# A change to a kernel

A Trainium2 kernel in Tile. Each change is traced through the code before it is run; then its result is given, and at the end why.

## The inputs

From the reference program:

~~~python
D_MODEL = 1024
BATCH = 1
SEQ = 512
DEPTH = 1
ATTN_HEAD_DIM = 64
ATTN_Q_HEADS = 16
ATTN_KV_HEADS = 2
ATTN_GROUP = ATTN_Q_HEADS // ATTN_KV_HEADS
ATTN_WIDTH = ATTN_Q_HEADS * ATTN_HEAD_DIM
ATTN_KV_WIDTH = ATTN_KV_HEADS * ATTN_HEAD_DIM
WINDOW = 128
ATTN_BLOCK = 128
HGRN_EXPAND = 128
HGRN_HEADS = D_MODEL // HGRN_EXPAND
HGRN_K = HGRN_EXPAND
HGRN_V = D_MODEL // HGRN_HEADS
HGRN_KEY_WIDTH = HGRN_HEADS * HGRN_K
HGRN_WIDTH = HGRN_HEADS * HGRN_V
CHUNK = 64
FFN_HIDDEN = -(-(8 * D_MODEL) // (3 * 256)) * 256
EPS = 1e-6
NEG_INF = -1e30
IN_SPLITS = (ATTN_WIDTH, ATTN_KV_WIDTH, ATTN_KV_WIDTH,
             HGRN_KEY_WIDTH, HGRN_KEY_WIDTH, HGRN_WIDTH, HGRN_WIDTH,
             D_MODEL, D_MODEL)
IN_WIDTH = sum(IN_SPLITS)
kernel_name = "hybrid_swa_sink_hgrn2_gated_block"
_drawn_inputs = setup_inputs
def setup_inputs(seed: int = 0) -> dict:
    key = jax.random.key(seed)
    ks = jax.random.split(key, 20)
    D, F = D_MODEL, FFN_HIDDEN
    nrm = lambda k, shape, fan_in: jax.random.normal(k, shape, jnp.float32) * fan_in ** -0.5
    gain = lambda k, shape: 1.0 + 0.05 * jax.random.normal(k, shape, jnp.float32)
    return {
        "x": jax.random.normal(ks[0], (BATCH, SEQ, D), jnp.float32),
        "norm_mix_g": gain(ks[1], (DEPTH, D)),
        "w_in": nrm(ks[2], (DEPTH, D, IN_WIDTH), D),
        "b_in": 0.01 * jax.random.normal(ks[3], (DEPTH, IN_WIDTH), jnp.float32),
        "attn_sinks": 0.5 * jax.random.normal(ks[4], (DEPTH, ATTN_Q_HEADS), jnp.float32),
        "hgrn_lb_logits": gain(ks[5], (DEPTH + 1, HGRN_KEY_WIDTH)),
        "hgrn_norm_g": gain(ks[6], (DEPTH, HGRN_WIDTH)),
        "w_branch_attn": nrm(ks[7], (DEPTH, ATTN_WIDTH, D), ATTN_WIDTH),
        "w_branch_hgrn": nrm(ks[8], (DEPTH, HGRN_WIDTH, D), HGRN_WIDTH),
        "w_out": nrm(ks[9], (DEPTH, D, D), D),
        "norm_ffn_g": gain(ks[10], (DEPTH, D)),
        "w_ffn_gate": nrm(ks[11], (DEPTH, D, F), D),
        "w_ffn_up": nrm(ks[12], (DEPTH, D, F), D),
        "w_ffn_down": nrm(ks[13], (DEPTH, F, D), F),
        "norm_final_g": gain(ks[14], (D,)),
    }
def setup_inputs(seed=0):
    import zlib
    import numpy as np
    out = dict(_drawn_inputs(seed))
    spreads = {}
    factors = {'b_in': 5.456, 'attn_sinks': 8.0, 'hgrn_lb_logits': 8.0, 'hgrn_norm_g': 3.5}
    for name, (base, spread) in spreads.items():
        noise = np.random.default_rng([zlib.crc32(name.encode()), seed]).standard_normal(out[name].shape)
        drawn = base * np.exp(spread * noise) if base else spread * noise
        out[name] = __import__('jax').numpy.asarray(drawn.astype(out[name].dtype))
    for name, factor in factors.items():
        out[name] = (out[name] * factor).astype(out[name].dtype)
    return out
~~~

## The kernel

This version passes the check below.

~~~python
from contextlib import ExitStack
import concourse.bass as bass
import concourse.tile as tile
from concourse import mybir
from concourse._compat import with_exitstack
from concourse.masks import make_identity
F32 = mybir.dt.float32
F32R = mybir.dt.float32r
U32 = mybir.dt.uint32
AF = mybir.ActivationFunctionType
ALU = mybir.AluOpType
AX = mybir.AxisListType
P = 128
S = 512
NT = S // P
D = 1024
KD = D // P
HID = 2816
NF = HID // P
EPS = 1e-6
NEG = -1e30
C_K, C_V, C_HQ, C_HF, C_HI, C_HG, C_GA, C_GB = (
    1024, 1152, 1280, 2304, 3328, 4352, 5376, 6400)
TAIL_F = 4
WARM = 28
AHEAD = 2
class Weights:
    def __init__(self, nc, pool, units):
        self.nc, self.pool = nc, pool
        self.units = units
        self.raw = {}
        self.grans = []
        for u, (kind, *_rest) in enumerate(units):
            self.grans += [(u, kind, 0), (u, kind, 1)]
        self.ready = {}
        self.done = 0
        self.pos = 0
    def load(self, u):
        if u >= len(self.units) or u in self.raw:
            return
        kind, w, c0 = self.units[u]
        t = self.pool.tile([P, 2048], F32, tag="raw", bufs=2, name=f"raw{u}")
        if kind == "f":
            self.nc.sync.dma_start(
                t.rearrange("p (f n) -> p f n", f=2),
                w[c0 * P:(c0 + 2) * P, :].rearrange("(f p) n -> p f n", p=P))
        else:
            self.nc.sync.dma_start(
                t.rearrange("p (k n) -> p k n", k=KD),
                w[:, c0:c0 + 256].rearrange("(k p) n -> p k n", p=P))
        self.raw[u] = t
    def load_half(self, u, half):
        kind, w, c0 = self.units[u]
        if u not in self.raw:
            self.raw[u] = self.pool.tile([P, 2048], F32, tag="raw", bufs=2, name=f"raw{u}")
        self.nc.sync.dma_start(
            self.raw[u].rearrange("p (k n) -> p k n", k=KD)[:, :, half * P:half * P + P],
            w[:, c0 + half * P:c0 + half * P + P].rearrange("(k p) n -> p k n", p=P))
    def split(self, i, pool=None, bufs=3, high=None, low=None):
        u, kind, half = self.grans[i]
        self.load(u)
        if u:
            self.load(u + 1)
        nc, raw = self.nc, self.raw[u]
        if kind == "c":
            src = raw.rearrange("p (k n) -> p k n", k=KD)[:, :, half * P:(half + 1) * P]
            shape = dict(k=KD)
        else:
            n = 256 if kind == "k" else 1024
            src = raw[:, half * 1024:(half + 1) * 1024].rearrange("p (k n) -> p k n", n=n)
            shape = dict(n=n)
        pool = pool or self.pool
        h = pool.tile([P, 1024], F32R, tag="wh", bufs=bufs, name=f"wh{i}")
        l = pool.tile([P, 1024], F32R, tag="wl", bufs=bufs, name=f"wl{i}")
        hv = h.rearrange("p (k n) -> p k n", **shape)
        lv = l.rearrange("p (k n) -> p k n", **shape)
        if high is None:
            nc.scalar.activation(hv, src, AF.Copy)
        else:
            high.tensor_copy(hv, src)
        (low or nc.vector).tensor_tensor(lv, src, hv.bitcast(F32), ALU.subtract)
        self.ready[i] = (hv, lv)
        self.done = i + 1
    def get(self, limit=None):
        i = self.pos
        self.pos += 1
        last = min(i + AHEAD, len(self.grans) - 1 if limit is None else limit)
        while self.done <= last:
            self.split(self.done)
        return self.ready.pop(i)
@with_exitstack
def block_kernel(ctx: ExitStack, tc: tile.TileContext, x, norm_mix_g, w_in, b_in,
                 attn_sinks, hgrn_lb_logits, hgrn_norm_g, w_branch_attn, w_branch_hgrn,
                 w_out, norm_ffn_g, w_ffn_gate, w_ffn_up, w_ffn_down, norm_final_g, out):
    nc = tc.nc
    dve, pool_e, pe = nc.vector, nc.gpsimd, nc.tensor
    tables = dict(last=None)
    def act(out_, in_, func, **kw):
        if func not in (AF.Sigmoid, AF.Exp, AF.Ln):
            return nc.scalar.activation(out_, in_, func, **kw)
        if tables["last"] is None:
            ins = nc.scalar.activation(out_, in_, func, **kw)
        else:
            with tc.issue_after(tables["last"]):
                ins = nc.scalar.activation(out_, in_, func, **kw)
        tables["last"] = getattr(ins, "ins", ins)
        return ins
    tt, stt = dve.tensor_tensor, dve.scalar_tensor_tensor
    x2, out2 = x[0], out[0]
    w_in, w_ba, w_bh, w_out = w_in[0], w_branch_attn[0], w_branch_hgrn[0], w_out[0]
    w_g, w_u, w_d = w_ffn_gate[0], w_ffn_up[0], w_ffn_down[0]
    def newpool(name, side, space=None):
        kw = dict(space=space) if space is not None else {}
        kw["reuse_waits"] = "tile"
        return tc.alloc_tile_pool(name=name, bufs=1, side=side, **kw)
    units = [("c", w_in, C_K), ("c", w_in, 0)]
    for p in range(1, 4):
        units += [("c", w_in, 256 * p), ("c", w_in, C_GA + 256 * (p - 1))]
    units += [("c", w_in, C_GA + 768)]
    for p in range(4):
        units += [("k", w_in, C_HI + 256 * p), ("c", w_in, C_HF + 256 * p),
                  ("c", w_in, C_HQ + 256 * p), ("c", w_in, C_HG + 256 * p)]
    for p in range(4):
        units += [("c", w_ba, 256 * p)]
    for p in range(4):
        units += [("c", w_in, C_GB + 256 * p), ("c", w_bh, 256 * p)]
    units += [("k", w_out, 256 * p) for p in range(4)]
    for p in range(NF // 2):
        units += [("c", w_g, 256 * p), ("c", w_u, 256 * p)]
    units += [("f", w_d, 2 * p) for p in range(NF // 2)]
    cst = newpool("cst", "left")
    wpool = newpool("w", "left")
    upool = newpool("u", "left")
    W = Weights(nc, wpool, units)
    ident = cst.tile([P, P], F32, name="ident")
    make_identity(nc, ident)
    ones = cst.tile([P, P], F32, name="ones")
    dve.memset(ones, 1.0)
    neghalf = cst.tile([P, 16], F32, name="neghalf")
    dve.memset(neghalf, -0.5)
    low = cst.tile([P, P], F32, name="low")
    pool_e.affine_select(low, ones, pattern=[[-1, P]], compare_op=ALU.is_ge, fill=0.0,
                         base=0, channel_multiplier=1)
    up = cst.tile([P, P], F32, name="up")
    pool_e.affine_select(up, ones, pattern=[[1, P]], compare_op=ALU.is_ge, fill=0.0,
                         base=0, channel_multiplier=-1)
    reset = cst.tile([P, S], F32, name="reset")
    dve.memset(reset, 1.0)
    dve.memset(reset.rearrange("p (a b) -> p a b", b=64)[:, :, 0:1], 0.0)
    low_m = low.bitcast(U32).unsqueeze(1).broadcast_to([P, NT, P])
    up_m = up.bitcast(U32).unsqueeze(1).broadcast_to([P, NT, P])
    spool = newpool("start", "right")
    psum = newpool("ps", "left", bass.MemoryType.PSUM)
    def ps1(shape, name):
        return psum.tile(shape, F32, tag="s1", bufs=3, name=name)
    def ps2(shape, name):
        return psum.tile(shape, F32, tag="s2", bufs=1, name=name)
    def psb(shape, name):
        return psum.tile(shape, F32, tag="big", bufs=3, name=name)
    xt = spool.tile([P, NT, D], F32, name="xt")
    rows = spool.tile([90, P], F32, name="rows")
    grow = spool.tile([8, P], F32, name="grow")
    def asrows(v):
        return v.rearrange("a (r c) -> (a r) c", c=P)
    def load_x(t):
        nc.sync.dma_start(xt[:, t, :], x2[t * P:(t + 1) * P, :])
    nc.scalar.dma_start(grow, asrows(norm_mix_g))
    load_x(0)
    load_x(1)
    W.load_half(0, 0)
    load_x(2)
    W.load_half(0, 1)
    load_x(3)
    W.load_half(1, 0)
    W.load_half(1, 1)
    nc.sync.dma_start(rows[0:58, :], asrows(b_in))
    nc.sync.dma_start(rows[58:66, :], asrows(norm_ffn_g))
    nc.sync.dma_start(rows[66:74, :], asrows(hgrn_norm_g))
    nc.sync.dma_start(rows[74:90, :], asrows(hgrn_lb_logits))
    sinks = cst.tile([P, 16], F32, name="sinks")
    nc.sync.dma_start(sinks, attn_sinks.broadcast_to([P, 16]))
    hib = cst.tile([P, D], F32, name="hib")
    nc.sync.dma_start(hib, b_in[0:1, C_HI:C_HI + D].broadcast_to([P, D]))
    pg = psb([P, P], "pg")
    for _ in range(WARM):
        pe.transpose(pg, ident, ident)
    prm = cst.tile([P, 90], F32, name="prm")
    g_mix = cst.tile([P, 8], F32, name="g_mix")
    uh = upool.tile([P, KD, S], F32R, name="uh")
    ul = upool.tile([P, KD, S], F32R, name="ul")
    def rms_scale(dst, ssq, n, tmp):
        dve.tensor_scalar(tmp, ssq, 1.0 / n, EPS, ALU.mult, ALU.add)
        pool_e.tensor_tensor(dst, tmp, neghalf[:, 0:tmp.shape[-1]], ALU.pow)
    def row_broadcast(dst, col, sp):
        diag = sp.tile([P, NT, P], F32, tag="diag", name="diag")
        for t in range(NT):
            dve.tensor_scalar(diag[:, t, :], ident, col[:, t:t + 1], None, ALU.mult)
        ps = ps1([P, S], "ps_bc")
        pe.matmul(ps, ones, diag.rearrange("p t c -> p (t c)"), start=True, stop=True)
        dve.tensor_copy(dst, ps)
    ssq = spool.tile([P, NT], F32, name="ssq")
    rstd = spool.tile([P, NT], F32, name="rstd")
    def normalize(t):
        junk = spool.tile([P, D], F32, tag="junk", bufs=2, name="junk")
        act(junk, xt[:, t, :], AF.Square, accum_out=ssq[:, t:t + 1])
        rms_scale(rstd[:, t:t + 1], ssq[:, t:t + 1], D, ssq[:, t:t + 1])
        dve.tensor_scalar(xt[:, t, :], xt[:, t, :], rstd[:, t:t + 1], None, ALU.mult)
    def transposed(half):
        xa = ps2([P, 4, 256], "xa")
        xb = [ps1([P, 2, 256], "xb") for _ in range(2)]
        views = [xa[:, j, :] for j in range(4)]
        views += [xb[j // 2][:, j % 2, :] for j in range(4)]
        for t2 in range(2):
            t = 2 * half + t2
            if half == 0:
                normalize(t)
            for j in range(KD):
                pe.transpose(views[j][:, t2 * P:t2 * P + P], xt[:, t, j * P:(j + 1) * P],
                             ident)
        return views
    def split_u(half, views):
        hs = slice(half * 256, half * 256 + 256)
        for j in range(KD):
            act(uh[:, j, hs], views[j], AF.Copy, scale=g_mix[:, j:j + 1])
            stt(ul[:, j, hs], views[j], g_mix[:, j:j + 1], uh.bitcast(F32)[:, j, hs],
                ALU.mult, ALU.subtract)
    def project_half(ps, w, half):
        (wh, wl), hs = w, slice(half * 256, half * 256 + 256)
        for k in range(KD):
            pe.matmul(ps[:, hs], wh[:, k, :], uh[:, k, hs], start=k == 0, stop=False)
            pe.matmul(ps[:, hs], wh[:, k, :], ul[:, k, hs], start=False, stop=False)
        for k in range(KD):
            pe.matmul(ps[:, hs], wl[:, k, :], uh[:, k, hs], start=False, stop=k == KD - 1)
    pe.transpose(pg[:, 0:8], grow, ident[0:8, 0:8])
    act(g_mix, pg[:, 0:8], AF.Copy)
    views = transposed(0)
    W.split(0)
    split_u(0, views)
    W.split(1, high=dve, low=pool_e)
    for t in (2, 3):
        normalize(t)
    views = transposed(1)
    psk, psv0 = psb([P, S], "ps_k"), psb([P, S], "ps_v")
    w0, w1 = W.get(limit=1), W.get(limit=1)
    project_half(psk, w0, 0)
    project_half(psv0, w1, 0)
    split_u(1, views)
    W.split(2, low=pool_e)
    w2 = W.get(limit=2)
    psq0 = psb([P, S], "ps_q0")
    project_half(psq0, w2, 0)
    project_half(psk, w0, 1)
    project_half(psv0, w1, 1)
    project_half(psq0, w2, 1)
    pp = ps1([P, 90], "pp")
    pe.transpose(pp, rows, ident[0:90, 0:90])
    dve.tensor_copy(prm, pp)
    g_ffn, g_hn, lg0, lg1 = prm[:, 58:66], prm[:, 66:74], prm[:, 74:82], prm[:, 82:90]
    sink8 = cst.tile([P, 16], F32, name="sink8")
    dve.tensor_scalar(sink8, sinks, 8.0, None, ALU.mult)
    spool.release()
    gpool = newpool("gates", "left")
    ypool = newpool("y", "right")
    h1 = newpool("h1", "right")
    ap = newpool("attn", "right")
    m1 = gpool.tile([P, KD, S], F32, name="m1")
    yh = ypool.tile([P, KD, S], F32R, tag="h", name="yh")
    yl = ypool.tile([P, KD, S], F32R, tag="l", name="yl")
    lb = cst.tile([P, 8], F32, name="lb")
    omlb = cst.tile([P, 8], F32, name="omlb")
    nhfb = cst.tile([P, 8], F32, name="nhfb")
    def lower_bounds():
        lmx = h1.tile([P, 8], F32, name="lmx")
        le = h1.tile([P, 16], F32, name="le")
        lsum = h1.tile([P, 8], F32, name="lsum")
        tt(lmx, lg0, lg1, ALU.max)
        tt(le[:, 0:8], lg0, lmx, ALU.subtract)
        tt(le[:, 8:16], lg1, lmx, ALU.subtract)
        act(le, le, AF.Exp)
        tt(lsum, le[:, 0:8], le[:, 8:16], ALU.add)
        dve.reciprocal(lsum, lsum)
        tt(lb, le[:, 0:8], lsum, ALU.mult)
        dve.tensor_scalar(omlb, lb, -1.0, 1.0, ALU.mult, ALU.add)
        dve.tensor_scalar(nhfb, prm[:, C_HF // P:C_HF // P + 8], -1.0, None, ALU.mult)
    def bias(col):
        return prm[:, col // P:col // P + 1]
    def mm3(ps, wh, wl, ah, al):
        for k in range(KD):
            pe.matmul(ps, wh[:, k, :], ah[:, k, :], start=k == 0, stop=False)
            pe.matmul(ps, wh[:, k, :], al[:, k, :], start=False, stop=False)
            pe.matmul(ps, wl[:, k, :], ah[:, k, :], start=False, stop=k == KD - 1)
            if k in (2, 5):
                yield
    def mm3n(ps, ah, al, t, wh, wl, k0, first, last):
        ts = slice(t * P, (t + 1) * P)
        for k in range(4):
            pe.matmul(ps, ah[:, k0 + k, ts], wh[:, k, :], start=first and k == 0, stop=False)
            pe.matmul(ps, ah[:, k0 + k, ts], wl[:, k, :], start=False, stop=False)
            pe.matmul(ps, al[:, k0 + k, ts], wh[:, k, :], start=False,
                      stop=last and k == 3)
    def project(evac, ah=uh, al=ul):
        wh, wl = W.get()
        ps = psb([P, S], "ps_big")
        yield from mm3(ps, wh, wl, ah, al)
        evac(ps)
        yield
    khh = [ap.tile([P, S], F32R, name=f"khh{g}") for g in range(2)]
    kll = [ap.tile([P, S], F32R, name=f"kll{g}") for g in range(2)]
    vhl = [ap.tile([P, NT, P], F32R, name=f"vhl{g}") for g in range(2)]
    bk = bias(C_K)
    for g in range(2):
        gs = slice(g * 64, g * 64 + 64)
        for half in range(2):
            hs = slice(half * 64, half * 64 + 64)
            act(khh[g][hs], psk[gs], AF.Identity, bias=bk[gs])
        for half in range(2):
            stt(kll[g][half * 64:half * 64 + 64], psk[gs], bk[gs], khh[g].bitcast(F32)[gs],
                ALU.add, ALU.subtract)
    vT = ap.tile([P, 2, S], F32, tag="yq", bufs=1, name="vT")[:, 0, :]
    act(vT, psv0, AF.Identity, bias=bias(C_V))
    def values():
        psv = ps1([P, NT, P], "psv")
        for n in range(NT):
            pe.transpose(psv[:, n, :], vT[:, n * P:(n + 1) * P], ident)
        for g in range(2):
            gs = slice(g * 64, g * 64 + 64)
            act(vhl[g][:, :, 0:64], psv[:, :, gs], AF.Copy)
            tt(vhl[g][:, :, 64:128], psv[:, :, gs], vhl[g].bitcast(F32)[:, :, 0:64],
               ALU.subtract)
    qsts = {}
    def evac_q(c):
        def go(ps):
            bq = bias(c)
            for par in range(2):
                q = ap.tile([P, S], F32R, tag="q", bufs=8, name="qst")
                rs = slice(par * 64, par * 64 + 64)
                ot = slice(64 - par * 64, 128 - par * 64)
                act(q[rs], ps[rs], AF.Identity, bias=bq[rs])
                stt(q[ot], ps[rs], bq[rs], q.bitcast(F32)[rs], ALU.add, ALU.subtract)
                qsts[c // 64 + par] = q
        return go
    def evac_ga(j):
        def go(ps):
            act(m1[:, j, :], ps, AF.Identity, bias=bias(C_GA + P * j))
        return go
    yqs, sts, terms_of = {}, {}, {}
    def scores(i, n):
        g = i // 2
        ns = slice(n * P, (n + 1) * P)
        sc = ps2([P, 4, 256], "sc")
        for a in range(4):
            q = qsts[4 * i + a][:, ns]
            if n == 0:
                o, ks = sc[:, a, 128:256], ns
            else:
                o, ks = sc[:, a, :], slice((n - 1) * P, (n + 1) * P)
            pe.matmul(o, q, khh[g][:, ks], start=True, stop=False)
            pe.matmul(o, q, kll[g][:, ks], start=False, stop=True)
        st = ap.tile([P, 4, 129], F32, tag="S", bufs=2, name="st")
        pool_e.tensor_copy(st[:, :, 128:129], sink8[:, 4 * i:4 * i + 4].unsqueeze(2))
        if n == 0:
            pool_e.memset(st[:, :, 0:128], NEG)
        else:
            act(st[:, :, 0:128], sc[:, :, 0:128], AF.Copy)
        dve.copy_predicated(st[:, :, 0:128], low_m, sc[:, :, 128:256])
        mx = ap.tile([P, 4], F32, tag="mx", bufs=2, name="mx")
        dve.tensor_reduce(mx, st, AX.X, ALU.max)
        dve.tensor_scalar(mx, mx, -0.125, None, ALU.mult)
        sm = ap.tile([P, 4], F32, tag="sm", bufs=2, name="sm")
        for a in range(4):
            act(st[:, a, :], st[:, a, :], AF.Exp, scale=0.125, bias=mx[:, a:a + 1],
                accum_out=sm[:, a:a + 1])
        dve.reciprocal(sm, sm)
        pr = st[:, :, 0:128]
        tt(pr, pr, sm.unsqueeze(2).broadcast_to([P, 4, P]), ALU.mult)
        sts[i, n] = pr
    def probs(i, n):
        pr = sts.pop((i, n))
        pt = ps1([P, 4, P], "pt")
        for a in range(4):
            pe.transpose(pt[:, a, :], pr[:, a, :], ident)
        ph = ap.tile([P, 4, P], F32R, tag="ph", bufs=2, name="ph")
        pl = ap.tile([P, 4, P], F32R, tag="pl", bufs=2, name="pl")
        act(ph, pt, AF.Copy)
        tt(pl, pt, ph.bitcast(F32), ALU.subtract)
        if n == 0:
            terms = [(n, ph), (n, pl)]
        else:
            cur, prev = [], []
            for nm, src in (("h", ph), ("l", pl)):
                c = ap.tile([P, 4, P], F32R, tag="c" + nm, bufs=1, name="c" + nm)
                pool_e.affine_select(c, src.bitcast(F32), pattern=[[0, 4], [1, P]],
                                     compare_op=ALU.is_ge, fill=0.0, base=0,
                                     channel_multiplier=-1)
                v = ap.tile([P, 4, P], F32R, tag="v" + nm, bufs=1, name="v" + nm)
                pool_e.affine_select(v, src.bitcast(F32), pattern=[[0, 4], [-1, P]],
                                     compare_op=ALU.is_ge, fill=0.0, base=-1,
                                     channel_multiplier=1)
                cur.append((n, c))
                prev.append((n - 1, v))
            terms = cur + prev
        terms_of[i, n] = terms
    def outputs(i, n):
        g = i // 2
        ns = slice(n * P, (n + 1) * P)
        if n == 0:
            yqs[i] = ap.tile([P, 2, S], F32, tag="yq", bufs=1, name="yq")
        yq = yqs[i]
        terms = terms_of.pop((i, n))
        pv = ps1([P, 4, P], "pv")
        for j, (kb, r) in enumerate(terms):
            pe.matmul(pv, vhl[g][:, kb, :], r, start=j == 0, stop=j == len(terms) - 1)
        lo = ap.tile([64, 4, P], F32, tag="lo", bufs=1, name="lo")
        act(lo, pv[64:128], AF.Copy)
        for par in range(2):
            sel = lambda z: z.rearrange("p (m two) c -> p m two c", two=2)[:, :, par, :]
            tt(yq[par * 64:par * 64 + 64, :, ns], sel(pv[0:64]), sel(lo), ALU.add)
        if n == NT - 1:
            ks = slice(2 * i, 2 * i + 2)
            act(yh[:, ks, :], yq, AF.Copy)
            tt(yl[:, ks, :], yq, yh.bitcast(F32)[:, ks, :], ALU.subtract)
    pools = {}
    def open_hgrn():
        ap.release()
        pools["o"] = newpool("o", "left")
        pools["h"] = newpool("h2", "right")
        pools["of"] = pools["o"].tile([P, KD, S], F32, name="of")
        pools["aT"] = [pools["h"].tile([P, NT, P], F32, name=f"aT{i}") for i in range(2)]
        for a in pools["aT"]:
            pool_e.memset(a, 0.0)
    def v8(z):
        return z.rearrange("p (n c) -> p n c", c=64)
    def v42(z):
        return z.rearrange("p (s two c) -> p s two c", two=2, c=64)
    hd_state = [dict() for _ in range(8)]
    vals = {}
    def T(tag, shape=(P, S), bufs=1, pool=None):
        return (pool or pools["h"]).tile(list(shape), F32, tag=tag, bufs=bufs, name=tag)
    def evac_f(hd):
        def go(ps):
            z = hd_state[hd]
            z["sn"], z["lf"] = T("sn", bufs=2, pool=h1), T("lf", bufs=4, pool=h1)
            act(z["lf"], ps, AF.Sigmoid, bias=bias(C_HF + P * hd))
            act(z["sn"], ps, AF.Sigmoid, bias=nhfb[:, hd:hd + 1], scale=-1.0)
            dve.tensor_scalar(z["lf"], z["lf"], omlb[:, hd:hd + 1], lb[:, hd:hd + 1],
                              ALU.mult, ALU.add)
        return go
    def evac_hq(hd):
        def go(ps):
            q = hd_state[hd]["q"] = T("q", bufs=2, pool=h1)
            bq = bias(C_HQ + P * hd)
            act(q, ps, AF.Sigmoid, bias=bq)
            stt(q, ps, bq, q, ALU.add, ALU.mult)
        return go
    def evac_hg(hd):
        def go(ps):
            sg = hd_state[hd]["sg"] = T("sg", bufs=4)
            act(sg, ps, AF.Sigmoid, bias=bias(C_HG + P * hd))
            act(m1[:, hd, :], m1[:, hd, :], AF.Sigmoid)
        return go
    def values_hgrn(p):
        wa, wb = W.get(), W.get()
        v = vals[p] = T("v", (P, NT, 256), 2, h1)
        for tp in range(2):
            ps = psb([P, 2, 256], "ps_v")
            for t2 in range(2):
                t = 2 * tp + t2
                mm3n(ps[:, t2, :], uh, ul, t, *wa, 0, True, False)
                yield
                mm3n(ps[:, t2, :], uh, ul, t, *wb, 4, False, True)
                tt(v[:, t, :], ps[:, t2, :], hib[:, 256 * p:256 * p + 256], ALU.add)
                if t2:
                    yield
    def hgrn_log(hd):
        z = hd_state[hd]
        act(z["lf"], z["lf"], AF.Ln)
    def hgrn_prep(hd):
        z = hd_state[hd]
        sn, g, q = z["sn"], z["lf"], z["q"]
        om = omlb[:, hd:hd + 1]
        b = g
        dve.tensor_tensor_scan(b, reset, g, 0.0, ALU.mult, ALU.add)
        b8 = v8(b)
        d = T("d")
        tt(v8(d), b8, b8[:, :, 31:32].broadcast_to([P, 8, 64]), ALU.subtract)
        e = T("e", bufs=2)
        tt(v8(e), b8[:, :, 63:64].broadcast_to([P, 8, 64]), b8, ALU.subtract)
        E1, E2 = T("E1", bufs=2), T("E2", bufs=2)
        act(E1, d, AF.Exp)
        act(E2, d, AF.Exp, scale=-1.0)
        act(e, e, AF.Exp)
        EB = b
        act(EB, b, AF.Exp)
        dec = T("dec", (P, 8), 2)
        dve.tensor_copy(dec, v8(EB)[:, :, 63])
        dec2 = T("dec2", (P, NT), 2)
        d42 = dec.rearrange("p (s two) -> p s two", two=2)
        tt(dec2, d42[:, :, 0], d42[:, :, 1], ALU.mult)
        tt(E1, q, E1, ALU.mult)
        stt(E2, sn, om, E2, ALU.mult, ALU.mult)
        K0 = T("K0", (P, NT, 64), 2)
        QE1 = T("QE1", (P, NT, 64), 2)
        KS, QS = e, EB
        stt(K0, v42(sn)[:, :, 0, :], om, v42(e)[:, :, 0, :], ALU.mult, ALU.mult)
        stt(v42(KS)[:, :, 1, :], v42(sn)[:, :, 1, :], om, v42(e)[:, :, 1, :],
            ALU.mult, ALU.mult)
        tt(v42(KS)[:, :, 0, :], K0, d42[:, :, 1:2].broadcast_to([P, NT, 64]), ALU.mult)
        tt(QE1, v42(q)[:, :, 1, :], v42(EB)[:, :, 1, :], ALU.mult)
        tt(v42(QS)[:, :, 0, :], v42(q)[:, :, 0, :], v42(EB)[:, :, 0, :], ALU.mult)
        tt(v42(QS)[:, :, 1, :], QE1, d42[:, :, 0:1].broadcast_to([P, NT, 64]), ALU.mult)
        z.update(E1=E1, E2=E2, K0=K0, QE1=QE1, KS=KS, QS=QS, dec2=dec2)
    def hgrn_intra(hd):
        z = hd_state[hd]
        pa = ps1([P, NT, P], "pa")
        pc = ps1([P, 2, P], "pc")
        for s in range(NT):
            ss = slice(s * P, (s + 1) * P)
            pe.matmul(pa[:, s, :], z["E2"][:, ss], z["E1"][:, ss], start=True, stop=True)
        for s in range(2):
            flat = [z[n].rearrange("p s c -> p (s c)")[:, s * P:(s + 1) * P]
                    for n in ("K0", "QE1")]
            pe.matmul(pc[:, s, :], *flat, start=True, stop=True)
        A = pools["aT"][hd % 2]
        dve.copy_predicated(A, up_m, pa)
        for par in range(2):
            ps = slice(par * 64, par * 64 + 64)
            dve.tensor_copy(
                A.rearrange("p (s two) c -> p s two c", two=2)[0:64, :, par, 64:128],
                pc[ps, :, ps])
    def hgrn_keys(hd):
        z = hd_state[hd]
        pk = ps1([P, 3, P], "pk")
        for s in range(3):
            pe.transpose(pk[:, s, :], z["KS"][:, s * P:(s + 1) * P], ident)
        kT = z["kT"] = T("kT", (P, 3, P))
        act(kT, pk, AF.Copy)
    def hgrn_states(hd):
        z = hd_state[hd]
        vs = z["v"] = vals[hd // 2][:, :, (hd % 2) * P:(hd % 2) * P + P]
        pu = ps1([P, 3, P], "pu")
        for s in range(3):
            pe.matmul(pu[:, s, :], z["kT"][:, s, :], vs[:, s, :], start=True, stop=True)
        st = z["st"] = T("st", (P, 3, P))
        dve.tensor_copy(st[:, 0, :], pu[:, 0, :])
        for s in (1, 2):
            stt(st[:, s, :], st[:, s - 1, :], z["dec2"][:, s:s + 1], pu[:, s, :],
                ALU.mult, ALU.add)
    def hgrn_outputs(hd):
        z = hd_state[hd]
        A = pools["aT"][hd % 2]
        po = ps1([P, NT, P], "po")
        for s in range(NT):
            pe.matmul(po[:, s, :], A[:, s, :], z["v"][:, s, :], start=True, stop=s == 0)
            if s:
                pe.matmul(po[:, s, :], z["QS"][:, s * P:(s + 1) * P], z["st"][:, s - 1, :],
                          start=False, stop=True)
        sq = z["sq"] = T("sq", (P, NT, P))
        act(sq, po, AF.Square)
        ss4, r4 = T("ss4", (P, NT), 2), T("r4", (P, NT), 2)
        dve.tensor_reduce(ss4, sq, AX.X, ALU.add)
        rms_scale(r4, ss4, P, ss4)
        tt(sq, po, r4.unsqueeze(2).broadcast_to([P, NT, P]), ALU.mult)
    def hgrn_gate(hd):
        z = hd_state[hd]
        pt = ps1([P, NT, P], "pot")
        for s in range(NT):
            pe.transpose(pt[:, s, :], z["sq"][:, s, :], ident)
        stt(pools["of"][:, hd, :], pt.rearrange("p s c -> p (s c)"), g_hn[:, hd:hd + 1],
            z["sg"], ALU.mult, ALU.mult)
    def evac_ya(j):
        def go(ps):
            tt(m1[:, j, :], ps, m1[:, j, :], ALU.mult)
        return go
    def stream():
        evac_q(0)(psq0)
        for i in range(4):
            for a in range(2):
                if i or a:
                    yield from project(evac_q(256 * i + P * a))
            if i:
                for a in range(2):
                    yield from project(evac_ga(2 * i - 2 + a))
        for a in range(2):
            yield from project(evac_ga(6 + a))
        for p in range(4):
            yield from values_hgrn(p)
            for ev in (evac_f, evac_hq, evac_hg):
                for a in range(2):
                    yield from project(ev(2 * p + a))
        for j in range(KD):
            yield from project(evac_ya(j), yh, yl)
    beside = {}
    def at(slot, f, *args):
        beside.setdefault(slot, []).append((f, args))
    at(0, values)
    at(3, lower_bounds)
    for s in range(16):
        g0 = 3 * (1 + s)
        at(g0, scores, s // 4, s % 4)
        at(g0 + 4, probs, s // 4, s % 4)
        at(g0 + 8, outputs, s // 4, s % 4)
    at(3 * (1 + 15) + 8, open_hgrn)
    for p in range(4):
        g0 = 3 * (15 + 8 * p) + 24
        for a in range(2):
            hd = 2 * p + a
            at(g0, hgrn_log, hd)
            at(g0 + 2 * a + 1, hgrn_prep, hd)
            o = g0 + 8 + 9 * a
            for dt, f in ((0, hgrn_intra), (1, hgrn_keys), (3, hgrn_states),
                          (6, hgrn_outputs), (10, hgrn_gate)):
                at(o + dt, f, hd)
    slot = 0
    for _ in stream():
        for f, args in beside.pop(slot, ()):
            f(*args)
        slot += 1
    for s in sorted(beside):
        for f, args in beside[s]:
            f(*args)
    pools["h"].release()
    h1.release()
    ohlp = newpool("ohl", "right")
    mp = newpool("m", "right")
    oh = ohlp.tile([P, KD, S], F32R, name="oh")
    ol = ohlp.tile([P, KD, S], F32R, name="ol")
    for j in range(KD):
        act(oh[:, j, :], pools["of"][:, j, :], AF.Copy)
        tt(ol[:, j, :], pools["of"][:, j, :], oh.bitcast(F32)[:, j, :], ALU.subtract)
    def run(gen):
        for _ in gen:
            pass
    mh = ypool.tile([P, KD, S], F32R, tag="h", name="mh")
    ml = ypool.tile([P, KD, S], F32R, tag="l", name="ml")
    for p in range(4):
        sgs = []
        def evac_gb(j):
            def go(ps):
                sg = mp.tile([P, S], F32, tag="sg", bufs=3, name="sgm")
                act(sg, ps, AF.Sigmoid, bias=bias(C_GB + P * j))
                sgs.append(sg)
            return go
        def evac_yb(j, sg):
            def go(ps):
                t = mp.tile([P, S], F32, tag="mt", bufs=2, name="mt")
                tt(t, ps, sg, ALU.mult)
                tt(t, t, m1[:, j, :], ALU.add)
                act(mh[:, j, :], t, AF.Copy)
                tt(ml[:, j, :], t, mh.bitcast(F32)[:, j, :], ALU.subtract)
            return go
        for a in range(2):
            run(project(evac_gb(2 * p + a)))
        for a in range(2):
            run(project(evac_yb(2 * p + a, sgs[a]), oh, ol))
    mp.release()
    ohlp.release()
    pools["o"].release()
    gpool.release()
    upool.release()
    hpool = newpool("hn", "left")
    u2pool = newpool("u2", "left")
    rp = newpool("r", "right")
    hn = hpool.tile([P, NT, D], F32, name="hn")
    for t in range(NT):
        nc.sync.dma_start(hn[:, t, :], x2[t * P:(t + 1) * P, :])
    u2h = u2pool.tile([P, KD, S], F32R, name="u2h")
    R = u2pool.tile([P, S], F32, name="R")
    u2l = u2pool.tile([P, KD, S], F32R, name="u2l")
    sq2 = rp.tile([P, NT, 4], F32, name="sq2")
    for c in range(4):
        cs = slice(256 * c, 256 * c + 256)
        pss = [(psb if t < 2 else ps1)([P, 256], "ps_o") for t in range(NT)]
        for half in range(2):
            wh, wl = W.get()
            for t in range(NT):
                mm3n(pss[t], mh, ml, t, wh, wl, 4 * half, half == 0, half == 1)
        px = ps2([P, 2, S], "px")
        for t in range(NT):
            tt(hn[:, t, cs], pss[t], hn[:, t, cs], ALU.add)
            for jj in range(2):
                j = 2 * c + jj
                pe.transpose(px[:, jj, t * P:(t + 1) * P], hn[:, t, j * P:(j + 1) * P], ident)
            jk = rp.tile([P, 256], F32, tag="jk", bufs=2, name="jk")
            act(jk, hn[:, t, cs], AF.Square, accum_out=sq2[:, t, c:c + 1])
        for jj in range(2):
            j = 2 * c + jj
            act(u2h[:, j, :], px[:, jj, :], AF.Copy, scale=g_ffn[:, j:j + 1])
            stt(u2l[:, j, :], px[:, jj, :], g_ffn[:, j:j + 1], u2h.bitcast(F32)[:, j, :],
                ALU.mult, ALU.subtract)
    sq = rp.tile([P, NT], F32, name="sq2s")
    dve.tensor_reduce(sq, sq2, AX.X, ALU.add)
    rstd2 = u2pool.tile([P, NT], F32, name="rstd2")
    rms_scale(rstd2, sq, D, sq)
    rp.release()
    ypool.release()
    zpool = newpool("z", "right")
    fp = newpool("f", "right")
    zh = zpool.tile([P, NF, S], F32R, name="zh")
    zl = zpool.tile([P, NF, S], F32R, name="zl")
    def fproject(then=None):
        wh, wl = W.get(limit=len(W.grans) - 1 - TAIL_F)
        ps = psb([P, S], "ps_f")
        run(mm3(ps, wh, wl, u2h, u2l))
        if then:
            then()
        return ps
    for p in range(NF // 2):
        gs = []
        for a in range(2):
            zg = fp.tile([P, S], F32, tag="zg", bufs=2, name="zg")
            first = p == 0 and a == 0
            tt(zg, fproject((lambda: row_broadcast(R, rstd2, u2pool)) if first else None),
               R, ALU.mult)
            sg = fp.tile([P, S], F32, tag="sg", bufs=2, name="sgf")
            act(sg, zg, AF.Sigmoid)
            pool_e.tensor_tensor(zg, zg, sg, ALU.mult)
            pool_e.tensor_tensor(zg, zg, R, ALU.mult)
            gs.append(zg)
        for a in range(2):
            f = 2 * p + a
            z = fp.tile([P, S], F32, tag="z", bufs=2, name="zz")
            tt(z, fproject(), gs[a], ALU.mult)
            act(zh[:, f, :], z, AF.Copy)
            tt(zl[:, f, :], z, zh.bitcast(F32)[:, f, :], ALU.subtract)
    fp.release()
    u2pool.release()
    wd = newpool("wd", "left")
    dp = newpool("d", "right")
    gfin = dp.tile([P, D], F32, name="gfin")
    nc.sync.dma_start(gfin, norm_final_g.unsqueeze(0).broadcast_to([P, D]))
    acc0 = ps2([P, 2, S], "acc0")
    acc = [[acc0[:, 0, :], acc0[:, 1, :]],
           [ps1([P, S], "acc1"), ps1([P, S], "acc1")],
           [ps1([P, S], "acc2"), psb([P, S], "acc2")],
           [psb([P, S], "acc3"), psb([P, S], "acc3")]]
    def down(t, f, wh, wl, halves):
        ts = slice(t * P, (t + 1) * P)
        for ah, wv in ((zh, wh), (zh, wl), (zl, wh)):
            for half in halves:
                pe.matmul(acc[t][half], ah[:, f, ts], wv[:, 0, half * S:half * S + S],
                          start=f == 0 and ah is zh and wv is wh,
                          stop=f == NF - 1 and ah is zl)
    for f in range(NF - TAIL_F):
        wh, wl = W.get(limit=len(W.grans) - 1 - TAIL_F)
        for t in range(NT):
            down(t, f, wh, wl, (0, 1))
    first = len(W.grans) - TAIL_F
    for i in range(first, len(W.grans)):
        W.split(i, wd, TAIL_F)
    for t in range(NT):
        y = dp.tile([P, D], F32, tag="y", bufs=2, name="yo")
        jk = dp.tile([P, D], F32, tag="jk", bufs=1, name="jkd")
        s2 = dp.tile([P, 4], F32, tag="s2", bufs=2, name="s2d")
        def residual(half):
            for c in (2 * half, 2 * half + 1):
                cs = slice(c * 256, c * 256 + 256)
                o = (c % 2) * 256
                tt(y[:, cs], acc[t][half][:, o:o + 256], hn[:, t, cs], ALU.add)
                act(jk[:, cs], y[:, cs], AF.Square, accum_out=s2[:, c:c + 1])
        for half in range(2):
            for f in range(NF - TAIL_F, NF):
                down(t, f, *W.ready[first + f - (NF - TAIL_F)], (half,))
            if t:
                residual(half)
        if not t:
            residual(0)
            residual(1)
        ya = dp.tile([P, S], F32, tag="ya", bufs=2, name="ya")
        pool_e.tensor_tensor(ya, y[:, 0:S], gfin[:, 0:S], ALU.mult)
        s1 = dp.tile([P, 1], F32, tag="s1", bufs=2, name="s1d")
        dve.tensor_reduce(s1, s2, AX.X, ALU.add)
        r1 = dp.tile([P, 1], F32, tag="r1", bufs=2, name="r1d")
        rms_scale(r1, s1, D, s1)
        dve.tensor_scalar(ya, ya, r1, None, ALU.mult)
        nc.sync.dma_start(out2[t * P:(t + 1) * P, 0:S], ya)
        stt(y[:, S:D], y[:, S:D], r1, gfin[:, S:D], ALU.mult, ALU.mult)
        nc.sync.dma_start(out2[t * P:(t + 1) * P, S:D], y[:, S:D])
    for pl in (dp, zpool):
        pl.release()
    for pl in (wd, hpool, wpool, cst):
        pl.release()
    psum.release()
_INS = ["x", "norm_mix_g", "w_in", "b_in", "attn_sinks", "hgrn_lb_logits", "hgrn_norm_g",
        "w_branch_attn", "w_branch_hgrn", "w_out", "norm_ffn_g", "w_ffn_gate", "w_ffn_up",
        "w_ffn_down", "norm_final_g"]
_OUTS = [((1, 512, 1024), "float32")]
def kernel(**inputs):
    import numpy as _np
    import concourse.bacc as _bacc
    import concourse.tile as _tile
    from concourse import mybir as _mybir
    from concourse.bass_utils import run_bass_kernel_spmd as _run
    nc = _bacc.Bacc("TRN2", target_bir_lowering=False, num_devices=1)
    arrays, args = {}, []
    for name in _INS:
        a = _np.ascontiguousarray(inputs[name])
        arrays[f"in_{name}_dram"] = a
        args.append(nc.dram_tensor(f"in_{name}_dram", a.shape, _mybir.dt.from_np(a.dtype),
                                   kind="ExternalInput").ap())
    for i, (shape, dtype) in enumerate(_OUTS):
        dt = _mybir.dt.from_np(_np.dtype(dtype))
        args.append(nc.dram_tensor(f"out_{i}_dram", shape, dt, kind="ExternalOutput").ap())
    with _tile.TileContext(nc, schedule_with_timeline_sim=True) as tc:
        block_kernel(tc, *args)
    r = _run(nc, [arrays], core_ids=[0])
    return r.results[0]["out_0_dram"]
~~~

## The check

Each version is built for the chip and then run in the instruction-level simulator with its race detector on. The run must end, and the outputs must be finite and agree with the reference within bounds. A version can fail by a data race, a semaphore race, a deadlock, NaN or inf, wrong values, a read of memory that it has not written, or a refusal by the build. The simulator fills memory that was never written with NaN and refuses most reads of bytes that still belong to an earlier tile. Tile gives a tile its slot at its first write; tiles of one tag take their slots in the order in which the code first writes them, while other ready work may be reordered; a deadlock over slots is found when the kernel is built. The race detector takes semaphore waits and drains, with what follows from them, as order. Queue order serves between TensorE's matmuls and transposes, except in the row-tile case below; on another engine it does not order a compute instruction's write after an earlier compute instruction's read, whatever the distance. It also counts as data races, when nothing orders them, two engines on one PSUM bank and 32-partition quadrant, reads included; two matmuls from different row tiles of one tiling mode into one bank and quadrant; and two Pool instructions in which different Q7 cores both read or both write the same 16 partitions, the cores being counted from each operand's start partition. A wait on an engine's compute instruction covers its earlier compute instructions. Most reads of SBUF or PSUM bytes last written under another tensor's name are refused, padding included.

## Change 1, to the kernel above

~~~diff
--- before.py
+++ after.py
@@ -95,6 +95,8 @@
     nc = tc.nc
     dve, pool_e, pe = nc.vector, nc.gpsimd, nc.tensor
     tables = dict(last=None)
+    def raw_ins(ins):
+        return getattr(ins, "ins", ins)
     def act(out_, in_, func, **kw):
         if func not in (AF.Sigmoid, AF.Exp, AF.Ln):
             return nc.scalar.activation(out_, in_, func, **kw)
@@ -103,7 +105,7 @@
         else:
             with tc.issue_after(tables["last"]):
                 ins = nc.scalar.activation(out_, in_, func, **kw)
-        tables["last"] = getattr(ins, "ins", ins)
+        tables["last"] = raw_ins(ins)
         return ins
     tt, stt = dve.tensor_tensor, dve.scalar_tensor_tensor
     x2, out2 = x[0], out[0]
@@ -123,7 +125,11 @@
     for p in range(4):
         units += [("c", w_ba, 256 * p)]
     for p in range(4):
-        units += [("c", w_in, C_GB + 256 * p), ("c", w_bh, 256 * p)]
+        units += [("c", w_in, C_GB), ("c", w_in, C_GB + 256)]
+    for p in range(4):
+        units += [("c", w_bh, 256 * p)]
+        if p < 2:
+            units += [("c", w_in, C_GB + 512 + 256 * p)]
     units += [("k", w_out, 256 * p) for p in range(4)]
     for p in range(NF // 2):
         units += [("c", w_g, 256 * p), ("c", w_u, 256 * p)]
@@ -221,9 +227,10 @@
     def split_u(half, views):
         hs = slice(half * 256, half * 256 + 256)
         for j in range(KD):
-            act(uh[:, j, hs], views[j], AF.Copy, scale=g_mix[:, j:j + 1])
-            stt(ul[:, j, hs], views[j], g_mix[:, j:j + 1], uh.bitcast(F32)[:, j, hs],
+            ins = act(uh[:, j, hs], views[j], AF.Copy, scale=g_mix[:, j:j + 1])
+            ins2 = stt(ul[:, j, hs], views[j], g_mix[:, j:j + 1], uh.bitcast(F32)[:, j, hs],
                 ALU.mult, ALU.subtract)
+        return raw_ins(ins), raw_ins(ins2)
     def project_half(ps, w, half):
         (wh, wl), hs = w, slice(half * 256, half * 256 + 256)
         for k in range(KD):
@@ -235,10 +242,12 @@
     act(g_mix, pg[:, 0:8], AF.Copy)
     views = transposed(0)
     W.split(0)
-    split_u(0, views)
-    W.split(1, high=dve, low=pool_e)
-    for t in (2, 3):
-        normalize(t)
+    after_h, after_l = split_u(0, views)
+    with tc.issue_after(after_l):
+        W.split(1, high=dve, low=pool_e)
+    with tc.issue_after(after_h):
+        for t in (2, 3):
+            normalize(t)
     views = transposed(1)
     psk, psv0 = psb([P, S], "ps_k"), psb([P, S], "ps_v")
     w0, w1 = W.get(limit=1), W.get(limit=1)
@@ -632,26 +641,27 @@
             pass
     mh = ypool.tile([P, KD, S], F32R, tag="h", name="mh")
     ml = ypool.tile([P, KD, S], F32R, tag="l", name="ml")
-    for p in range(4):
-        sgs = []
-        def evac_gb(j):
-            def go(ps):
-                sg = mp.tile([P, S], F32, tag="sg", bufs=3, name="sgm")
-                act(sg, ps, AF.Sigmoid, bias=bias(C_GB + P * j))
-                sgs.append(sg)
-            return go
-        def evac_yb(j, sg):
-            def go(ps):
-                t = mp.tile([P, S], F32, tag="mt", bufs=2, name="mt")
-                tt(t, ps, sg, ALU.mult)
-                tt(t, t, m1[:, j, :], ALU.add)
-                act(mh[:, j, :], t, AF.Copy)
-                tt(ml[:, j, :], t, mh.bitcast(F32)[:, j, :], ALU.subtract)
-            return go
-        for a in range(2):
-            run(project(evac_gb(2 * p + a)))
-        for a in range(2):
-            run(project(evac_yb(2 * p + a, sgs[a]), oh, ol))
+    sgs = {}
+    def evac_gb(j):
+        def go(ps):
+            sgs[j] = mp.tile([P, S], F32, tag="sg", bufs=6, name="sgm")
+            act(sgs[j], ps, AF.Sigmoid, bias=bias(C_GB + P * j))
+        return go
+    def evac_yb(j):
+        def go(ps):
+            t = mp.tile([P, S], F32, tag="mt", bufs=2, name="mt")
+            tt(t, ps, sgs[j], ALU.mult)
+            tt(t, t, m1[:, j, :], ALU.add)
+            act(mh[:, j, :], t, AF.Copy)
+            tt(ml[:, j, :], t, mh.bitcast(F32)[:, j, :], ALU.subtract)
+        return go
+    for j in range(4):
+        run(project(evac_gb(j)))
+    for j in range(KD):
+        run(project(evac_yb(j), oh, ol))
+        if j % 2 and j < 4:
+            for a in range(2):
+                run(project(evac_gb(j + 3 + a)))
     mp.release()
     ohlp.release()
     pools["o"].release()
~~~

### Trace

1. The diff, hunk by hunk.
 - `raw_ins` helper added; `act` stores `tables["last"] = raw_ins(ins)`.
 - `units`: the lines for the GB and `w_bh` weights are rewritten. This alters the order and length of `W.grans`, and with it every later DMA source.
 - `split_u` returns the last ScalarE and last VectorE instructions (`ins`, `ins2`).
 - `W.split(1, ...)` goes under `issue_after(after_l)`, and `normalize(2)`, `normalize(3)` under `issue_after(after_h)`.
 - Gate stage: `sgs` becomes a dict, tag `sg` goes from 3 to 6 bufs, and the order is GB j=0..3, then yb j=0..7 with GB 4..7 interleaved.

2. `raw_ins` is the same `getattr(ins, "ins", ins)` as the removed expression, so `act` behaves as before. It is defined above `act` in the same function body and is visible to `split_u`. `stt` is `dve.scalar_tensor_tensor`; its return value goes through the same getattr. Nothing changes in the data here.

3. Can the new `issue_after` edges make a cycle? `after_h` is the ScalarE copy of j=7 in `split_u(0)`. It needs `views[7]`, which transposes of `xt` tiles 0 and 1 write, and `g_mix`. None of these needs `normalize(2)` or `W.split(1)`. `after_l` is the VectorE subtraction for j=7, needing only `views[7]`, `g_mix` and `uh`. In `W.split(1)`, gran 1 has u=0, so `self.load(0)` returns at once and the `if u:` prefetch is skipped; the block holds one VectorE copy and one Pool subtraction. The edge applies to instructions on the same engine only: the VectorE copy follows `after_l`. In `normalize`, the ScalarE Square follows `after_h`. All edges point from earlier-traced work to later-traced work, and the slots of `wh`, `wl` and `junk` do not hold back `split_u(0)`. No cycle.

4. Space of the gate stage with `sg` at 6. Per partition: `raw` 2×8 KiB, `wh` and `wl` 3×4 KiB each, giving 40 KiB; `uh`/`ul` 32; `m1` 16; `of` 16; `yh`/`yl` slots 32; `oh`/`ol` 32; `mp` 12+4=16; `cst` about 9. The total is near 193 KiB against about 208 usable, so there is room well beyond 5 KiB.

5. Slots of `sg`, by hand. GB 0..3 take four slots; yb0 and yb1 read `sgs[0]`, `sgs[1]`; after j=1 GB 4 and 5 take slots five and six; yb2 and yb3 follow; after j=3 GB 6 and 7 reuse the slots of `sgs[0]`, `sgs[1]`, whose last readers are the already traced `tt(t, ps, sgs[j], ALU.mult)`. `j + 3 + a` gives 4,5 for j=1 and 6,7 for j=3. Every `sgs[j]` is assigned before yb j reads it, since `run` drains the generator. This loop is consistent on its own.

6. Does the weight list agree with that loop? The loop needs grans: GB0..3 (units C_GB, C_GB+256), bh0,1 (unit 0), GB4,5 (C_GB+512), bh2,3 (unit 256), GB6,7 (C_GB+768), bh4..7. That is 8 units, 16 grans. The printed list after the change reads:
 `for p in range(4):` (unchanged context line)
 `units += [("c", w_in, C_GB), ("c", w_in, C_GB + 256)]`
 The loop header stayed, and the body does not use p. It therefore appends the pair four times: 8 units, 16 grans of GB. Then the second loop appends bh0, GB512, bh256, GB768, bh512, bh768: 6 units, 12 grans. The list holds 28 grans where 16 are taken, an excess of 12.

7. First trips of the gate stage. `W.get()` is a plain counter (`i = self.pos; self.pos += 1`). GB j=0..3 pop the first four grans: C_GB halves 0,1 and C_GB+256 halves 0,1, which are right. yb0 then pops gran five, which is C_GB half 0 again, from `w_in`, not `w_bh`. Its shape is [P,8,128], so nothing objects: `mm3` runs with wrong weights. All twelve remaining gets also come from the repeated GB pairs, so the gate stage ends having consumed exactly those 16 grans and not one `w_bh` column. This alone makes the values wrong.

8. The next stage, `w_out`. It calls `W.get()` twice per c, 8 gets, expecting kind "k" with `n=256`, shape [P,4,256]. The next grans are bh0 halves, then GB512, bh256, GB768, all kind "c": `raw.rearrange("p (k n) -> p k n", k=KD)[:, :, half * P:(half + 1) * P]`, shape [P,8,128]. `mm3n(pss[t], mh, ml, t, wh, wl, ...)` issues `pe.matmul(ps, ah[:, k0 + k, ts], wh[:, k, :], ...)` with `ps` [128,256] and a moving operand `wh[:, k, :]` of [128,128]. A matmul streams one output column per moving column, as the Trainium skill's TensorE page describes (N columns in, N out), so a 256-column output for 128 moving columns is not a legal instruction.

9. Does the mismatch escape if that matmul were accepted? After `w_out`, the FFN takes 44 gets. The first four are bh512 and bh768 (kind "c"); the fifth is the first `w_out` gran, kind "k", shape [P,4,256]. `mm3` runs `for k in range(KD)` and reaches `wh[:, 4, :]` on a dimension of size 4, an out-of-range index while the kernel is being traced. Its moving width is also 256 against `ps` [P,512] with output partitions 256 from a stationary `wh[:, k, :]` of 256 columns, above the 128 array limit. Later `down` would slice `wv[:, 0, half * S:half * S + S]` out of "c" grans 128 wide. So several malformed operands arise, all during construction and independent of any schedule.

10. Correction to step 7 on order: wrong weights are traced first, but they only show when the program runs. The malformed matmul and index stop the build before any number is computed.

11. Weighing. The ordering hints and the `sg` tag hold up. The deciding fault is the repeated GB pair under the retained `for p in range(4):`, which shifts every later gran by 12. It would give wrong values if the program were ever run, but it first meets matmul operands of mismatched shape in the `w_out` stage, and an out-of-range index in the FFN. The forecast is that the build refuses the kernel.

Verdict before the run: the build refuses it (chance of passing: 2 in 100).

### Result

The version was refused by the build.

~~~text
AssertionError: matmul output free dimension mismatch: expected 128 (rhs free dimension), but got 256
  line 814, in kernel: block_kernel(tc, *args)
  line 686, in block_kernel: mm3n(pss[t], mh, ml, t, wh, wl, 4 * half, half == 0, half == 1)
  line 306, in mm3n: pe.matmul(ps, ah[:, k0 + k, ts], wh[:, k, :], start=first and k == 0, stop=False)
~~~

## Trying a fix

Step 8 found it: the 128 in the message is the "c" gran's `wh[:, k, :]` and the 256 is `pss[t]`, in the first `w_out` product. The loop header named in step 6 set it off; the C_GB pair must be appended once.

~~~diff
--- before.py
+++ after.py
@@ -125,6 +125,5 @@
     for p in range(4):
         units += [("c", w_ba, 256 * p)]
-    for p in range(4):
-        units += [("c", w_in, C_GB), ("c", w_in, C_GB + 256)]
+    units += [("c", w_in, C_GB), ("c", w_in, C_GB + 256)]
     for p in range(4):
         units += [("c", w_bh, 256 * p)]
~~~

The list now gives 8 units, 16 grans, in the order taken: GB 0 to 3, `w_bh` 0 and 1, GB 4 and 5, `w_bh` 2 and 3, GB 6 and 7, `w_bh` 4 to 7. Then `w_out` meets its "k" grans. At most four `sg` tiles still await a reader, against six slots, and about 193 KiB fits. The remaining risk is in the `issue_after` edges, which only point forward; a pass is likely. Chance of passing: 93 in 100.

The patched version passed the check.

The pass confirms that the list now fits the gets of every stage, so the patch cures the fault for the check; the patched version was not run on a chip. It adds no order and gives up no part of the change, and the code shows no other such header to mend. The `issue_after` edges and the six `sg` slots passed together with it, and no run tested either alone.

## Why change 1 failed

The deciding rule comes from the kernel's code: `get` only counts on with `self.pos` and never compares a gran's source or kind with what the stage wants. Only the order and number of `units` tie the two together. Before the change, one loop over `p` appended a GB unit and a `w_bh` unit per trip, and the gate loop took both pairs per trip.

On a chip. The build refuses this version, so no program exists and nothing reaches a chip.

The trace in hindsight. The forecast was right. Step 6 decided it by counting the grans listed against those taken, and step 8 reached the very matmul in the message.

Step 7, "All twelve remaining gets": after yb0's own get, 11 remain; twelve counts yb0's.

Step 9, "Its moving width is also 256": in `mm3` the moving operand is `ah[:, k, :]`, here `u2h`, 512 wide and equal to `ps`; only the stationary `wh[:, k, :]` is 256 wide. It is already above the limit of 128 at `k=0`, so the trace's index at `k=4` would not be the first fault met there.

The build stopped before the FFN and `down` mismatches of step 9 were reached, and the wrong weights of step 7 were never computed. The patched version has none of them, since the shift is gone. Its pass also agrees with steps 3 to 5 on the issue edges, space and the `sg` slots.

To carry over. When a change reorders a list that a bare counter consumes, count the entries each loop appends, checking that a retained loop header still uses its variable, and compare them in order and kind with the gets of every stage after it.
